# A change to a kernel

A Trainium2 kernel in raw Bass. Each change is traced through the code before it is run; then its result is given, and at the end why.

## The inputs

From the reference program:

~~~python
D_MODEL = 1024
BATCH = 1
SEQ = 512
DEPTH = 1
ATTN_HEADS = 8
ATTN_KV_HEADS = 2
ATTN_HEAD_DIM = 64
Q_PER_KV = ATTN_HEADS // ATTN_KV_HEADS
WINDOW = 128
ATTN_BLOCK = WINDOW
ATTN_WIDTH = ATTN_HEADS * ATTN_HEAD_DIM
KV_WIDTH = ATTN_KV_HEADS * ATTN_HEAD_DIM
HGRN_HEADS = 4
HGRN_KEY_DIM = 128
HGRN_VAL_DIM = 128
HGRN_WIDTH = HGRN_HEADS * HGRN_VAL_DIM
HGRN_KEY_WIDTH = HGRN_HEADS * HGRN_KEY_DIM
HGRN_CHUNK = 32
MIX_WIDTH = ATTN_WIDTH + HGRN_WIDTH
IN_SPLITS = [ATTN_WIDTH, KV_WIDTH, KV_WIDTH, HGRN_KEY_WIDTH, HGRN_KEY_WIDTH, HGRN_WIDTH, HGRN_WIDTH]
IN_WIDTH = sum(IN_SPLITS)
N_GROUPS = 4
EXPERTS_PER_GROUP = 8
N_EXPERTS = N_GROUPS * EXPERTS_PER_GROUP
TOP_K = 2
EXPERT_FF = D_MODEL // 4
NORM_EPS = 1e-6
NEG_INF = -1e30
CTX_LEN = 256
GRID_W = 64
SGU_WIDTH = 1024
SGU_GROUPS = 8
SGU_GROUP_DIM = SGU_WIDTH // SGU_GROUPS
CHUNK = 128
TINY_DIM = 64
ATTN_BLOCK_2 = 128
ROPE_BASE = 10000.0
NA_HEADS = 16
NA_HEAD_DIM = 32
NA_WIDTH = NA_HEADS * NA_HEAD_DIM
def setup_inputs(seed=0):
    out = dict(first_inputs(seed))
    for name, value in second_inputs(seed + 1).items():
        if name != "x":
            out[name + "_2"] = value
    return out
def setup_inputs(seed=0):
    import zlib
    import numpy as np
    out = dict(_drawn_inputs(seed))
    spreads = {}
    factors = {'ln1_pre': 2.955,
     'ln1_post': 3.207,
     'ln2_post': 13.303,
     'attn_out_norm': 3.31,
     'hgrn_lb': 8.0,
     'hgrn_out_norm': 3.701,
     'b_router_group': 8.0,
     'b_router_expert': 3.698,
     'b_in_2': 15.474,
     'sgu_ln_b_2': 82.647,
     'na_rpb_2': 29.793,
     'attn_sinks': 8.0,
     'ctx_2': 25.84,
     'b_ada_2': 3.023,
     'sgu_ln_g_2': 9.554,
     'sgu_b_s_2': 9.303,
     'c_ctx_2': 6.795,
     'tiny_w_o_2': 3.37,
     'b_router_2': 3.001}
    for name, (base, spread) in spreads.items():
        noise = np.random.default_rng([zlib.crc32(name.encode()), seed]).standard_normal(out[name].shape)
        drawn = base * np.exp(spread * noise) if base else spread * noise
        out[name] = __import__('jax').numpy.asarray(drawn.astype(out[name].dtype))
    for name, factor in factors.items():
        out[name] = (out[name] * factor).astype(out[name].dtype)
    return out
~~~

## The kernel

This version passes the check below. Parts that the changes do not touch are left out, as marked.

~~~python
import concourse.bass as bass
from concourse import mybir
from contextlib import ExitStack
F32 = mybir.dt.float32
F32R = mybir.dt.float32r
BF16 = mybir.dt.bfloat16
I32 = mybir.dt.int32
U32 = mybir.dt.uint32
ALU = mybir.AluOpType
ACT = mybir.ActivationFunctionType
AXX = mybir.AxisListType.X
EPS = 1e-6
# ... lines 13 to 24 left out
class Book:
    def __init__(self, make):
        self.make, self.counting, self.sems, self.stages = make, True, {}, []
    def sem(self, name):
        if self.counting:
            return None
        if name not in self.sems:
            self.sems[name] = self.make(name)
        return self.sems[name]
class Stage:
# ... lines 35 to 37 left out
    def up(self, who, *key, by=1):
# ... lines 39 to 43 left out
        return self.book.sem(f"{self.name}_{who}"), by
    def to(self, *key):
# ... lines 46 to 48 left out
        return self.book.sem(f"{self.name}_{who}"), value
class Waits:
    def __init__(self, eng):
        self.eng, self.seen = eng, {}
    def wait_ge(self, sem, value):
        if sem is not None and self.seen.get(id(sem), 0) < value:
            self.eng.wait_ge(sem, value)
            self.seen[id(sem)] = value
# ... lines 57 to 86 left out
def build(nc, a, out):
    ctx = ExitStack()
    with ctx:
# ... lines 90 to 93 left out
        psum = [ctx.enter_context(nc.psum_tensor(f"ps{i}", [128, 512], F32))[:, :] for i in range(8)]
        banks = Ring(book, "bank", psum)
# ... lines 96 to 121 left out
        ident = mem(128)
# ... lines 123 to 207 left out
        def pe_turn(pe, w, st, tag, k, srcs, out, nt=4, order=None):
# ... lines 209 to 211 left out
            for t in range(nt):
                z = pe.transpose(b.ap[:, t * 128:(t + 1) * 128], srcs(t), ident)
            z.then_inc(*st.up("pe", tag, "T", k))
        def sp_weight(sp, w, st, i, src, n, out, order=None):
# ... lines 216 to 279 left out
        def act_first(act, w):
            for i, (dst, src) in enumerate(((vec1, a["vec1"]), (ident, a["ident"]), (vec2, a["vec2"]))):
# ... lines 282 to 307 left out
        def sp_ada(sp, w, n, order=None):
# ... lines 309 to 338 left out
        def pe_ada_fold(pe, w, n, order=None):
# ... lines 340 to 343 left out
            for c in range(4):
                z = pe.transpose(b.ap[:, c * 128:(c + 1) * 128], MS[n % 2][:, c * 128:(c + 1) * 128], ident)
# ... lines 346 to 360 left out
        def dve_diag(dve, w, st, tag, layer, sec, G, need=()):
# ... lines 362 to 365 left out
            for c in range(8):
                col = MOD[:, (sec * 8 + c) * width:(sec * 8 + c) * width + 1]
                dve.tensor_scalar(G[:, c * 128:(c + 1) * 128], ident, col, None, ALU.mult).then_inc(
# ... lines 369 to 842 left out
        def pe_turn1(pe, w, n):
            P = PP[n % 2]
            for hp in range(4):
# ... lines 846 to 849 left out
                for hh in range(2):
                    for part in (0, 1) if n else (1,):
                        z = pe.transpose(b.ap[:, (hh * 2 + part) * 128:(hh * 2 + part + 1) * 128],
                                         P[:, 2 * hp + hh, part * 128:(part + 1) * 128], ident)
# ... lines 854 to 897 left out
        def pe_head(pe, w, h):
# ... lines 899 to 902 left out
            for t in range(4):
                z = pe.transpose(b.ap[:, t * 128:(t + 1) * 128], E3[:, h, t * 128:(t + 1) * 128], ident)
# ... lines 905 to 1036 left out
        def pe_tile_turn(pe, w, st, t, xn, nt=4):
            for half in range(2):
# ... lines 1039 to 1042 left out
                for c in range(4):
                    k = 4 * half + c
                    z = pe.transpose(b.ap[:, c * 128:(c + 1) * 128], xn[:, t, k * 128:(k + 1) * 128], ident)
# ... lines 1046 to 1056 left out
        def pe_tile_major(pe, w, st, t, halves=range(2)):
            for half in halves:
# ... lines 1059 to 1062 left out
                for c in range(4):
                    z = pe.transpose(b.ap[:, c * 128:(c + 1) * 128], ht3[:, 4 * half + c, t * 128:(t + 1) * 128], ident)
# ... lines 1065 to 1182 left out
        def pe_token_major(pe, w, st):
            for t in range(4):
                for half in range(2):
# ... lines 1186 to 1188 left out
                    for c in range(4):
                        z = pe.transpose(b.ap[:, c * 128:(c + 1) * 128], ht3[:, 4 * half + c, t * 128:(t + 1) * 128], ident)
# ... lines 1191 to 1328 left out
        class Experts:
            def __init__(self, tag, E, V, K, S, mask, maskr, weights, H, gu, dn, Y):
# ... lines 1331 to 1347 left out
                if S == E:
                    self.lxg, self.lyb, self.lpb = XG[0:2], YB[2:4], [v[:, 0:512] for v in PBT[0:2]]
                    self.lxb, self.lhb, self.ltb = ([v[:, 0:n] for v in b] for b, n in ((XB, 512), (HB, 128), (TB, 128)))
                else:
                    self.lxg, self.lyb, self.lxb = ([X[:, o + 512 * j:o + 512 * j + 512] for j in range(2)] for o in (0, 1024, 2048))
# ... lines 1353 to 1445 left out
        def pe_loop_tables(pe, w, x):
# ... lines 1447 to 1450 left out
            pe.matmul(b.ap[:, 0:128], bc(x.oe, [128, 128]), ident, start=True, stop=True)
            pe.matmul(b.ap[:, 128:256], bc(x.base, [128, 128]), ident, start=True, stop=True).then_inc(*x.st.up("pe", "tabs"))
# ... lines 1453 to 1498 left out
        def pool_gather(pool, w, x, u):
# ... lines 1500 to 1504 left out
            pool.indirect_dma_start(XG[u % NX], None, x.H, bass.IndirectOffsetOnAxis(ap=GI[:, u:u + 1], axis=0),
                                    bounds_check=1023, oob_is_err=False).then_inc(*x.st.up(f"xg{u % NX}", "xg", u, by=16))
# ... lines 1507 to 1512 left out
        def pe_xrows(pe, w, x, e):
            for v in range(x.V):
# ... lines 1515 to 1518 left out
                w.wait_ge(*x.st.to("xg", u))
                for c in range(4):
                    z = pe.transpose(b.ap[:, c * 128:(c + 1) * 128], XG[u % NX][:, c * 128:(c + 1) * 128], ident)
# ... lines 1522 to 1532 left out
        def sp_expert(sp, w, x, e, parts=range(3)):
# ... lines 1534 to 1592 left out
        def pe_hidden(pe, w, x, e):
# ... lines 1594 to 1597 left out
            for v in range(x.V):
                z = pe.transpose(b.ap[:, v * 128:(v + 1) * 128], HB[e % 2][:, v * 128:(v + 1) * 128], ident)
# ... lines 1600 to 1682 left out
        def act_experts(act, w, x, lo, hi):
            if lo == 0:
                act_xrows(act, w, x, 0)
            for e in range(lo, hi + 1):
                if e < hi:
                    act_gate(act, w, x, e)
                if e < hi and e + 1 < x.E:
                    act_xrows(act, w, x, e + 1)
                if x.V == 1:
                    act_ctx(act, w, e)
        def dve_first_masks(dve, w, x):
            dve_mask(dve, w, x, 0)
            for q in range(NP4):
                if q == 0 and x.V == 1:
                    dve_tokens(dve, w, x, 0, "nt")
                if q + 1 < NP4:
                    dve_mask(dve, w, x, q + 1)
                if q or x.V == 2:
                    dve_tokens(dve, w, x, q, "nt")
        def dve_numbered(dve, w, x):
            dve_counts(dve, w, x)
            dve_ranks(dve, w, x)
            dve_weight_parts(dve, w, x)
        def dve_experts(dve, w, x, L, lo, hi):
            for e in range(lo, hi + 1):
                if e > lo:
                    dve_hidden(dve, w, x, e - 1)
                if e < hi:
                    dve_gate(dve, w, x, e)
                if e == 0:
                    for q in range(NP4):
                        dve_rows(dve, w, x, q)
                    dve_mask(dve, w, x, NP4)
                    if x.V == 2:
                        dve_gate_halves(dve, w, x)
                q = x.pair_at(e) if e < hi else None
                if q is not None:
                    if q + 1 < x.NP:
                        dve_mask(dve, w, x, q + 1)
                    dve_tokens(dve, w, x, q, "nr")
                    dve_rows(dve, w, x, q)
                if e > lo:
                    for v in range(x.V):
                        dve_down(dve, w, x, x.V * (e - 1) + v)
                if x.V == 2 and e in (8, 10, 12, 14):
                    dve_base(dve, w, (e - 8) // 2)
                if e == 1:
                    dve_loop_tables(dve, w, x)
                elif e == 2:
                    dve_loop_tabs(dve, w, x)
                if e == x.F - 3:
                    dve_further_masks(dve, w, x, L)
                if e == x.F - 2:
                    dve_further_tokens(dve, w, x, L)
                if x.V == 1:
                    dve_g2(dve, w, e)
                    dve_ctx(dve, w, e)
        def pool_clear(pool, w, x, need):
            for key in need:
                w.wait_ge(*key)
            pool.memset(XGALL, 0.0).then_inc(*x.st.up("pool", "clear"))
        def pool_experts(pool, w, x, L, lo, hi):
            ahead = NX // x.V
            for u in range(NX if lo == 0 else 0):
                pool_gather(pool, w, x, u)
            for e in range(lo, hi):
                if e + ahead < x.E:
                    for v in range(x.V):
                        pool_gather(pool, w, x, x.V * (e + ahead) + v)
                if e == x.F - 1:
                    pool_further_fetches(pool, w, x, L)
                for v in range(x.V):
                    pool_scatter(pool, w, x, x.V * e + v)
        def sp_experts(sp, w, x, lo, hi):
            for e in range(lo, hi):
                sp_expert(sp, w, x, e)
        class Further:
            def __init__(self, x):
                self.x, self.st = x, stage("f" + x.tag)
            def sem(self, name):
# ... lines 1763 to 1774 stand in the diff
            return i * (2 * KV) + (KV * j + step + 1 + PREV)
        def further_base(dve, x, e, n, at_):
            return dve.tensor_tensor(LTMP[:, 4 * n:4 * n + 4].unsqueeze(2), x.posq[:, :, bass.ds(e, 1)],
                                     bc(at_.unsqueeze(1), [128, 4, 1]), ALU.subtract)
        def further_mask(dve, x, n):
            return dve.tensor_tensor(cut(x.lpb[n], 4), bc(iotaD[:, 0:128].unsqueeze(1), [128, 4, 128]),
                                     bc(LTMP[:, 4 * n:4 * n + 4].unsqueeze(2), [128, 4, 128]), ALU.is_equal)
        def number_at(n):
            return psum[2][:, 8 * n + 16:8 * n + 22]
        def further_number(pe, x, n, e):
            return pe_mm(pe, [(cut(x.lpb[n], 4)[:, t, :], x.RW[:, t, bass.ds(e, 1), :].rearrange("p e j -> p (e j)"))
                              for t in range(4)], number_at(n), check=True)
        def further_place(dve, n):
            return dve.tensor_scalar(LPL[:, n:n + 1], number_at(n)[:, 0:1], HK[:, 0:1], None, ALU.add)
        def further_token(dve, n):
            return dve.tensor_tensor(LIX[n][0], LPL[:, n:n + 1], number_at(n)[:, 1:2], ALU.add)
        def further_start(dve, x, n):
            return dve.tensor_scalar(LIX[n][1], LIX[n][0], float(x.K), x.KH, ALU.mult, ALU.add)
        def further_row(dve, n):
            return dve.tensor_tensor(LROW[:, n:n + 1], LIX[n][1], number_at(n)[:, 2:3], ALU.add)
        def further_up(dve, n):
            return dve.tensor_copy(LIX[n][2], LROW[:, n:n + 1])
        def further_weight(dve, n):
            return dve.tensor_reduce(LIX[n][3], number_at(n)[:, 3:6], AXX, ALU.add)
        def further_result(dve, x, n):
            if x.V == 2:
                return dve.scalar_tensor_tensor(x.lyb[n], psum[6 + n], LIX[n][3], GHV, ALU.mult, ALU.mult)
            return dve.tensor_scalar(x.lyb[n], psum[6 + n], LIX[n][3], None, ALU.mult)
        def further_fetch(pool, x, n):
            return pool.indirect_dma_start(x.lxg[n], None, x.H, bass.IndirectOffsetOnAxis(ap=LIX[n][0], axis=0),
                                           bounds_check=1023, oob_is_err=False)
        def block_expert(eng, x, at_):
            return 0 if book.counting else eng.value_load(x.tab[0:1, at_], min_val=0, max_val=x.E - 1)
        def turns(eng, x):
            return eng.value_load(x.nov[0:1, 0:1], min_val=0, max_val=32)
        def last_user(x, ring_length, n):
            return max(u for u in range(x.V * x.E) if u % ring_length == n)
        def dve_further_masks(dve, w, x, L):
            st = L.st
            w.wait_ge(*x.st.to("tab"))
            w.wait_ge(*x.st.to("tabB"))
            w.wait_ge(*x.st.to("nov"))
            if x.S == x.E:
                w.wait_ge(*x.st.to("nr", x.NP - 1))
            else:
                w.wait_ge(*cb.to("base", 3))
            for n in range(2):
                e = block_expert(dve, x, slice(n, n + 1))
                further_base(dve, x, e, n, x.tabB[:, n:n + 1]).then_inc(*st.up("dve", "base", n))
            for n in range(2):
                w.wait_ge(*st.to("base", n))
                further_mask(dve, x, n).then_inc(*st.up("dve", "P", n))
        def pe_further_numbers(pe, w, x, L):
            st = L.st
            b = banks.turn(st, ("ni",), ("ws",), [2])
            for f in b.free:
                w.wait_ge(*f)
            w.wait_ge(*x.st.to("tab"))
            w.wait_ge(*st.to("P", 1))
            for n in range(2):
                e = block_expert(pe, x, slice(n, n + 1))
                further_number(pe, x, n, e).then_inc(*st.up("pe", "ni", n))
        def dve_further_tokens(dve, w, x, L):
            st = L.st
            w.wait_ge(*st.to("ni", 1))
            for n in range(2):
                further_place(dve, n).then_inc(*st.up("dve", "g0", n))
            for n in range(2):
                w.wait_ge(*st.to("g0", n))
                further_token(dve, n).then_inc(*st.up("dve", "gi", n))
            w.wait_ge(*st.to("gi", 1))
            further_start(dve, x, 0).then_inc(*st.up("dve", "s1"))
            w.wait_ge(*st.to("s1"))
            further_row(dve, 0).then_inc(*st.up("dve", "si"))
            further_weight(dve, 0).then_inc(*st.up("dve", "ws"))
        def pool_further_fetches(pool, w, x, L):
            w.wait_ge(*L.st.to("gi", 1))
            if x.S == x.E:
                for n in range(2):
                    w.wait_ge(*x.st.to("xt", last_user(x, NX, n)))
            else:
                w.wait_ge(*cb.to("base", 3))
            if not book.counting:
                for n in range(2):
                    further_fetch(pool, x, n).then_inc(L.sem(f"xg{n}"), 16)
        def dve_further(dve, w, x, L):
            w.wait_ge(*x.st.to("d", x.S - 1))
            if book.counting:
                return
            n = turns(dve, x)
            sp_, sa, sv = L.sem("pe"), L.sem("act"), L.sem("dve")
            with dve.If(n > 0):
                with dve.Fori(0, n) as i:
                    for j in range(2):
                        m = 1 - j
                        e = block_expert(dve, x, bass.ds(i * 2 + (j + 2), 1))
                        further_base(dve, x, e, j, x.tabB[:, bass.ds(i * 2 + (j + 2), 1)]).then_inc(sv, 1)
                        dve.wait_ge(sv, v_at(i, j, LTM))
                        further_mask(dve, x, j).then_inc(sv, 1)
                        dve.wait_ge(sa, a_at(i, j, LSILU))
                        dve.tensor_tensor(x.lhb[j], x.lhb[j], psum[3 + j][:, 128:256], ALU.mult).then_inc(sv, 1)
                        dve.wait_ge(sp_, p_at(i, j, LHT))
                        dve.tensor_copy(x.ltb[j], psum[5][:, 0:128]).then_inc(sv, 1)
                        further_place(dve, j).then_inc(sv, 1)
                        dve.wait_ge(sv, v_at(i, j, LGP))
                        further_token(dve, j).then_inc(sv, 1)
                        further_start(dve, x, m).then_inc(sv, 1)
                        dve.wait_ge(sv, v_at(i, j, LS1))
                        further_row(dve, m).then_inc(sv, 1)
                        further_weight(dve, m).then_inc(sv, 1)
                        dve.wait_ge(sp_, p_at(i, j, LD))
# ... lines 1886 to 1891 stand in the diff
            w.wait_ge(*x.st.to("h", x.S - 1))
            w.wait_ge(*x.st.to("hte", x.S - 1))
            for u in range(x.V * x.S - 2, x.V * x.S):
                w.wait_ge(*x.st.to("xe", u if x.S == x.E else u + 2))
                w.wait_ge(*x.st.to("y", u))
            if book.counting:
                return
# ... lines 1899 to 1912 stand in the diff
                        pe.wait_ge(L.sem(f"w1{j}"), i * 16 + 16)
                        pe_gate_part(pe, psum[3 + j], x.lxb[j], lambda k: c1[:, k - 4, :], range(4, 8), 0).then_inc(sp_, 1)
# ... lines 1915 to 1920 stand in the diff
                        pe.wait_ge(sv, v_at(i, j, LHTE))
                        pe_down_part(pe, psum[6 + j], x.ltb[j], c2, 0).then_inc(sp_, 1)
        def pe_further_read(pe, x, L):
            if not book.counting:
                pe.wait_ge(L.sem("dve"), turns(pe, x) * (2 * KV) + PREV)
        def act_further(act, w, x, L):
            w.wait_ge(*x.st.to("nov"))
            w.wait_ge(*x.st.to("g", x.S - 1))
            w.wait_ge(*x.st.to("ht", x.S - 1))
            w.wait_ge(*L.st.to("ws"))
            if book.counting:
                return
            n = turns(act, x)
            sp_, sa = L.sem("pe"), L.sem("act")
            with act.If(n > 0):
                with act.Fori(0, n) as i:
                    for j in range(2):
                        act.wait_ge(sp_, p_at(i, j, LXT))
                        act.activation(x.lxb[j], psum[j], ACT.Copy).then_inc(sa, 1)
                        act.wait_ge(sp_, p_at(i, j, LG1))
                        act.activation(x.lhb[j], psum[3 + j][:, 0:128], ACT.Silu).then_inc(sa, 1)
        def pool_further(pool, w, x, L):
            st = L.st
            w.wait_ge(*x.st.to("nov"))
            if x.S == x.E:
                for j in range(2):
                    w.wait_ge(*x.st.to("yo", last_user(x, NY, 2 + j)))
            if not book.counting:
                for j in range(2):
                    pool.indirect_dma_start(x.lyb[j], None, x.H, bass.IndirectOffsetOnAxis(ap=GI[:, 0:1], axis=0),
                                            bounds_check=1023, oob_is_err=False).then_inc(L.sem(f"yo{j}"), 16)
                sp_, sa, sv = L.sem("pe"), L.sem("act"), L.sem("dve")
                n = turns(pool, x)
                with pool.If(n > 0):
                    with pool.Fori(0, n) as i:
                        for j in range(2):
                            pool.wait_ge(sv, v_at(i, j, LGI))
                            pool.sem_inc(L.sem("mark"), 1)
                            further_fetch(pool, x, j).then_inc(L.sem(f"xg{j}"), 16)
                            pool.wait_ge(sv, v_at(i, j, LY))
                            pool.sem_inc(L.sem("mark"), 1)
                            pool.indirect_dma_start(x.Y, bass.IndirectOffsetOnAxis(ap=LIX[j][2], axis=0), x.lyb[j], None,
                                                    bounds_check=1024 * x.K - 1, oob_is_err=False).then_inc(L.sem(f"yo{j}"), 16)
                for name in ("xg0", "xg1", "yo0", "yo1"):
                    pool.wait_ge(L.sem(name), n * 16 + 16)
                    pool.sem_inc(L.sem("mark"), 1)
            if x.S == x.E:
                for u in range(x.V * x.E - NY, x.V * x.E):
                    w.wait_ge(*x.st.to("yo", u))
                w.wait_ge(*x.st.to("xg", x.V * x.E - 1))
            pool.sem_inc(*st.up("pool", "over"))
        def sp_further_load(sp, x, L, fw, q, j, e):
            src = (x.gu[bass.ds(e, 1), 0], x.gu[bass.ds(e, 1), 1], x.dn[bass.ds(e, 1)])[q]
            sp.dma_start(fw[3 * j + q].ap, src.rearrange("a p n -> (a p) n")).then_inc(L.sem(f"w{q}{j}"), 16)
        def sp_further_first(sp, x, L, fw):
            sp.sem_inc(L.sem("pe"), PRE)
            sp.sem_inc(L.sem("dve"), PREV)
            n = turns(sp, x)
            with sp.If(n > 0):
                for j in range(2):
                    e = block_expert(sp, x, slice(j, j + 1))
                    for q in range(3):
                        for f in fw[3 * j + q].free:
                            sp.wait_ge(*f)
                        sp_further_load(sp, x, L, fw, q, j, e)
            return n
        def sp_further_rest(sp, x, L, fw, n):
            with sp.If(n > 1):
                with sp.Fori(0, n - 1) as i:
                    for j in range(2):
                        e = block_expert(sp, x, bass.ds(i * 2 + (j + 2), 1))
                        for q, step in enumerate((LG0, LG1, LD)):
                            sp.wait_ge(L.sem("pe"), p_at(i, j, step))
                            sp_further_load(sp, x, L, fw, q, j, e)
        def sp_further(sp, w, x, L):
            fw = [ring.turn(L.st, ("w", q), ("over",)) for q in range(6)]
            w.wait_ge(*x.st.to("tab"))
            w.wait_ge(*x.st.to("nov"))
            if book.counting:
                return
            n = sp_further_first(sp, x, L, fw)
            sp_further_rest(sp, x, L, fw, n)
            with sp.If(n > 0):
                for q in range(3):
                    for j in range(2):
                        sp.wait_ge(L.sem(f"w{q}{j}"), n * 16)
                        sp.sem_inc(L.sem("mark"), 1)
        def sp_further_among(sp, w, x, L):
            fw = [ring.turn(L.st, ("w", q), ("over",)) for q in range(6)]
            for s in fw:
                ring.until[s.at] = []
            w.wait_ge(*x.st.to("tab"))
            w.wait_ge(*x.st.to("nov"))
            n = 0 if book.counting else sp_further_first(sp, x, L, fw)
            for s in fw:
                for f in s.free:
                    w.wait_ge(*f)
            sp_expert(sp, w, x, x.S)
            sp_expert(sp, w, x, x.S + 1, (0, 1))
            if not book.counting:
                sp_further_rest(sp, x, L, fw, n)
# ... lines 2022 to 2028 stand in the diff
            w.wait_ge(*L.st.to("over"))
            for k in range(x.K // 2):
                done = x.V * (x.E - x.K + 2 * k + 2)
                for u in range(done - NY, done):
                    w.wait_ge(*x.st.to("yo", u))
                for t in range(4):
                    s = ring.turn(st, ("rows", t, k), ("summed", t, k) if k % 2 else ("acc", t, 1 if k == 0 else 5 if t < 2 else 4))
                    for f in s.free:
                        w.wait_ge(*f)
                    sp.dma_start(s.ap, rows[t * 128:(t + 1) * 128, 2048 * k:2048 * k + 2048]).then_inc(*s.up())
        def dve_result_row(dve, w, st, t, r, last):
            s = ring.of(st, "rows", t, r // 2)
            w.wait_ge(*s.landed)
            w.wait_ge(*last)
            dve.tensor_tensor(acc3[:, t, :], acc3[:, t, :], s.ap[:, 1024 * (r % 2):1024 * (r % 2) + 1024], ALU.add).then_inc(
                *st.up("dve", "acc", t, r))
        def dve_result_rows(dve, w, x, st, k):
            for t in range(4):
                for i in range(2 if k == 0 or t < 2 else 1):
                    r = 2 * k + i
                    dve_result_row(dve, w, st, t, r, st.to("acc", t, r - 1 if i else 1) if r else st.to("base", t))
        def pe_results(pe, w, x, st):
            bs = {}
            for t in range(4):
                for half in range(2):
                    b = bs[t, half] = banks.turn(st, ("sum", t, half), ("x", t, half), [2 * t + half])
                    for f in b.free:
                        w.wait_ge(*f)
                s = ring.of(st, "rows", t, 1)
                w.wait_ge(*s.landed)
                for half in range(2):
                    for i in range(2):
                        c = 1024 * i + 512 * half
                        z = pe.matmul(bs[t, half].ap, ident, s.ap[:, c:c + 512], start=i == 0, stop=False)
                z.then_inc(*st.up("pe", "summed", t, 1))
            for t in (2, 3):
                s = ring.of(st, "rows", t, 2)
                w.wait_ge(*s.landed)
                for half in range(2):
                    z = pe.matmul(bs[t, half].ap, ident, s.ap[:, 1024 + 512 * half:1536 + 512 * half], start=False, stop=False)
                z.then_inc(*st.up("pe", "fifth", t))
            for t in range(4):
                s = ring.of(st, "rows", t, 3)
                w.wait_ge(*s.landed)
                for half in range(2):
                    for i in range(2):
                        c = 1024 * i + 512 * half
                        z = pe.matmul(bs[t, half].ap, ident, s.ap[:, c:c + 512], start=False, stop=i == 1)
                    z.then_inc(*st.up("pe", *(("summed", t, 3) if half else ("half", t))))
        xa = Experts("a", 32, 1, 2, 32, m1v, M1, w1v, H1, a["egu1"], a["ed1"], Y1)
        fa = Further(xa)
        ca = stage("ca")
        RES1 = [2, 3, NS + 5, NS + 6]
        CX, HCS = NS + 3, NS + 4
        def sp_more(x, at, until):
            ring.order.insert(at[0], at[1])
            ring.until[at[1]] = until
        CTXJ, CTXS = [13, 14, 4, 11, 12], [4, 5, NS + 7, NS + 8, NS + 7]
        def sp_ctx(sp, w, c):
            i = CTXJ[c]
            s = ring.turn(w2, ("cw", i), ("ctx", i), [CTXS[c]])
            for f in s.free:
                w.wait_ge(*f)
            sp.dma_start(s.ap[:, 0:width2(i)], SRC2[i]).then_inc(*s.up())
        def sp_xa(sp, w):
            for i in (3, 4):
                sp_more(xa, (NS + i - 3, NS + i), [(w1, ("mm", 10, 1))])
            for i in (0, 1, 2):
                sp_more(xa, (NS + i + 2, NS + i), [(n2, ("hrows", 3)), (n2, ("tm", 3, 1)), (xa.st, ("xg", 0))])
            sp_more(xa, (NS + 2, NS + 10), [(n2, ("w", 3))])
            sp_more(xa, (NS + 6, NS + 9), [(n2, ("hrows", 3)), (n2, ("tm", 3, 1)), (xa.st, ("xg", 0))])
            for e in range(xa.E):
                sp_expert(sp, w, xa, e)
                if e == 5:
                    ring.order.remove(CX)
                    ring.order.remove(HCS)
                if e == 8:
                    s = ring.turn(nc_, ("ctx",), ("xn", 1), [CX])
                    for f in s.free:
                        w.wait_ge(*f)
# ... lines 2109 to 2233 left out
        def act_l2(act, w):
# ... lines 2235 to 2270 left out
            act.activation(cut(TWO[64:72, :], 8), bc(ident[64:72, 64:72].unsqueeze(2), [8, 8, 128]), ACT.Copy).then_inc(
# ... lines 2272 to 2491 left out
        def pe_ta_turned(pe, w):
            for q in range(2):
# ... lines 2494 to 2497 left out
                for t in range(4):
                    z = pe.transpose(b.ap[0:64, t * 128:(t + 1) * 128], RO[q][:, t * 64:(t + 1) * 64], ident)
                z.then_inc(*ta.up("pe", "q", q))
        def pe_ta_ready(pe, w, half):
# ... lines 2502 to 2505 left out
            for g in range(4):
                z = pe.transpose(b.ap[:, g * 128:(g + 1) * 128], WSQ[:, 4 * half + g, :], ident)
# ... lines 2508 to 2519 left out
        def pe_ta_turns(pe, w, k):
# ... lines 2521 to 2524 left out
            for c in range(6):
                bb = b1 if c < 4 else b2
                z = pe.transpose(bb.ap[:, c % 4 * 128:(c % 4 + 1) * 128], PBUF[k % 3][:, c * 128:(c + 1) * 128], ident)
# ... lines 2528 to 2536 left out
        def pe_ta_total(pe, w):
# ... lines 2538 to 2541 left out
            for t in range(4):
                z = pe.transpose(b.ap[0:64, t * 128:(t + 1) * 128], TO[:, t * 64:(t + 1) * 64], ident)
# ... lines 2544 to 2851 left out
        def pe_turns(pe, w, n, rs):
            for r in rs:
# ... lines 2854 to 2857 left out
                for k in range(4):
                    z = pe.transpose(b.ap[:, k * 128:(k + 1) * 128], P8[4 * (n % 2) + r][:, k * 128:(k + 1) * 128], ident)
# ... lines 2860 to 2885 left out
        def pe_value_rows(pe, w, gs):
            for g in gs:
# ... lines 2888 to 2891 left out
                for c in range(4):
                    z = pe.transpose(b.ap[:, c * 128:(c + 1) * 128], VT[:, c, 128 * g:128 * g + 128], ident)
# ... lines 2894 to 2922 left out
        def pe_part(pe, w, n):
            b_, j, step = part(n)
            i, js = 15 + b_, slice(j * 128, (j + 1) * 128)
            if step < 2:
                q = step
# ... lines 2928 to 2937 left out
            else:
                half = step - 2
# ... lines 2940 to 2949 left out
        def act_gate_a(act, w, n):
            b_, j, step = part(n)
            i, c = 15 + b_, 2 * b_ + j
            if step == 1:
# ... lines 2954 to 2958 left out
        def act_split(act, w, n):
            b_, j, step = part(n)
            if j and step < 2:
                act_hi(act, w, w2, 16 + b_, step, W2S, 2048)
        def dve_gate_a(dve, w, n):
            b_, j, step = part(n)
            c = 2 * b_ + j
            if step == 3:
# ... lines 2967 to 2970 left out
        def dve_split_rest(dve, w, n):
            b_, j, step = part(n)
            if j and step in (1, 2):
                dve_lo(dve, w, w2, 16 + b_, step - 1, W2S, 2048)
# ... lines 2975 to 3337 left out
        def sp_xb(sp, w):
            sp_more(xb, (3, NS + 10), [(sh, ("d", 3, 1)), (xb.st, ("part", 2)), (xb.st, ("xg", 0))])
            for i, at_ in enumerate((6, 7, 8, NS + 9)):
                sp_more(xb, (i + 3, at_), [(n3, ("hrows", 3)), (n3, ("tm", 3, 1)), (sh, ("gu", 1, 1)), (xb.st, ("xg", 0))])
# ... lines 3342 to 3506 left out
def _lay(i):
# ... lines 3508 to 3530 left out
    o["ident"] = np.eye(128, dtype=f)
# ... lines 3532 to 3617 left out
~~~

## The check

Each version is built for the chip and then run in the instruction-level simulator with its race detector on. The run must end, and the outputs must be finite and agree with the reference within bounds. A version can fail by a data race, a semaphore race, a deadlock, NaN or inf, wrong values, a read of memory that it has not written, or a refusal by the build. The simulator fills memory that was never written with NaN and refuses most reads of bytes that still belong to an earlier tile.

## Change 1, to the kernel above

~~~diff
--- before.py
+++ after.py
@@ -1763,12 +1763,12 @@
                 return book.sem("mark" if name == "mark" else f"l{self.x.tag}_{name}")
             def slots(self):
                 return [ring.of(self.st, "w", q).ap for q in range(6)]
-        KP, KA, KV, PRE, PREV = 6, 2, 11, 13, 1
-        LXT, LG0, LG1, LNI, LHT, LD = range(6)
+        KP, KA, KV, PRE, PREV, AHEAD = 6, 2, 11, 13, 1, 3
+        LG0, LG1, LNI, LXT, LHT, LD = range(6)
         LXE, LSILU = range(2)
         LTM, LP, LH, LHTE, LGP, LGI, LS1, LSI, LWS, LUP, LY = range(11)
         def p_at(i, j, step):
-            return i * (2 * KP) + (KP * j + step + 1 + PRE)
+            return i * (2 * KP) + (KP * j + step + 1 + PRE + AHEAD - (KP if step == LXT else 0))
         def a_at(i, j, step):
             return i * (2 * KA) + (KA * j + step + 1)
         def v_at(i, j, step):
@@ -1886,6 +1886,10 @@
                         dve.wait_ge(L.sem(f"yo{j}"), i * 16 + 16)
                         further_up(dve, j).then_inc(sv, 1)
                         further_result(dve, x, j).then_inc(sv, 1)
+        def further_turn(pe, x, j):
+            for c in range(4):
+                z = pe.transpose(psum[j][:, c * 128:(c + 1) * 128], x.lxg[j][:, c * 128:(c + 1) * 128], ident)
+            return z
         def pe_further(pe, w, x, L):
             w.wait_ge(*x.st.to("nov"))
             w.wait_ge(*L.st.to("ws"))
@@ -1899,14 +1903,12 @@
             n = turns(pe, x)
             sp_, sa, sv = L.sem("pe"), L.sem("act"), L.sem("dve")
             fw = L.slots()
+            pe.wait_ge(L.sem("xg0"), 16)
+            further_turn(pe, x, 0).then_inc(sp_, AHEAD)
             with pe.If(n > 0):
                 with pe.Fori(0, n) as i:
                     for j in range(2):
                         c0, c1, c2 = cut(fw[3 * j], 4), cut(fw[3 * j + 1], 4), cut(fw[3 * j + 2], 2)
-                        pe.wait_ge(L.sem(f"xg{j}"), i * 16 + 16)
-                        for c in range(4):
-                            z = pe.transpose(psum[j][:, c * 128:(c + 1) * 128], x.lxg[j][:, c * 128:(c + 1) * 128], ident)
-                        z.then_inc(sp_, 1)
                         pe.wait_ge(L.sem(f"w0{j}"), i * 16 + 16)
                         pe.wait_ge(sa, a_at(i, j, LXE))
                         pe_gate_part(pe, psum[3 + j], x.lxb[j], lambda k: c0[:, k, :], range(4), 0).then_inc(sp_, 1)
@@ -1915,6 +1917,8 @@
                         e = block_expert(pe, x, bass.ds(i * 2 + (j + 2), 1))
                         pe.wait_ge(sv, v_at(i, j, LP))
                         further_number(pe, x, j, e).then_inc(sp_, 1)
+                        pe.wait_ge(L.sem(f"xg{1 - j}"), i * 16 + 16 * (j + 1))
+                        further_turn(pe, x, 1 - j).then_inc(sp_, 1)
                         pe.wait_ge(sv, v_at(i, j, LH))
                         pe.transpose(psum[5][:, 0:128], x.lhb[j], ident).then_inc(sp_, 1)
                         pe.wait_ge(L.sem(f"w2{j}"), i * 16 + 16)
@@ -2022,7 +2026,7 @@
             parts = [(x.S + 1, 2)] + [(x.S + 2, i) for i in range(3)] + [(x.S + 3, i) for i in range(3)]
             for k, (e, i) in enumerate(parts):
                 if k < 6 and not book.counting:
-                    sp.wait_ge(L.sem("pe"), n * (2 * KP) + (KP * (k // 3) + (LG0, LG1, LD)[k % 3] + 1 + PRE - 2 * KP))
+                    sp.wait_ge(L.sem("pe"), n * (2 * KP) + (KP * (k // 3) + (LG0, LG1, LD)[k % 3] + 1 + PRE + AHEAD - 2 * KP))
                 sp_expert(sp, w, x, e, (i,))
         def sp_results(sp, w, x, L, st):
             rows = x.Y.rearrange("(p k h) d -> p (k h d)", k=x.K, h=2)
~~~

### Trace

1. The diff, in order.
 - Constants: `AHEAD = 3` is new. PE steps are renumbered `LG0, LG1, LNI, LXT, LHT, LD` = 0..5. `p_at` adds 3, and subtracts 6 for `LXT`. Semaphore touched: `L.sem("pe")`.
 - New `further_turn(pe, x, j)`: four transposes of `x.lxg[j]` into `psum[j]`, columns 0..511.
 - `pe_further`: before the `If`, wait `xg0` >= 16, one turn for j=0, `then_inc(sp_, AHEAD)`. The turn at the head of each block goes.
 - In the block, after `further_number`: wait `xg{1-j}` >= `i*16 + 16*(j+1)`, turn `1-j`, `+1`.
 - `sp_further_among`: its wait gains `AHEAD`.

2. The count of `L.sem("pe")`. SP adds `PRE` = 13, PE adds 3, so the base is 16. Each block then adds LG0, LG1, LNI, LXT, LHT, LD in program order, six, equal to `KP`.
 - Block (0,0): LG0 reaches 17, and `p_at(0,0,LG0)` = 0+1+13+3 = 17. LG1 18, LNI 19, the turn 20, LHT 21, LD 22. `p_at(0,0,LHT)` = 21 and `p_at(0,0,LD)` = 22.
 - The turn at 20 is for j=1: `p_at(0,1,LXT)` = 6+4+16-6 = 20. Equal.
 - Block (0,1): LG0 23, its turn 26 for j=0 of trip 1. `p_at(1,0,LXT)` = 12+4+16-6 = 26. Equal.
 - Trip 5, j=1: `p_at(5,1,LXT)` = 60+6+4+16-6 = 80. The actual value is 16+60+4 = 80.
 - First: `p_at(0,0,LXT)` = 14. The count jumps to 16.

3. Can the wait for 14 pass without the first turn? SP's 13 and PE's 3 have no printed order. 13 alone is below 14, and 3 alone is below 14. The next PE increment, LG0, stands behind `pe.wait_ge(sa, a_at(i, j, LXE))`, which needs this very ACT copy. So exactly both increments are required, in either order. The previous 13+1 had the same need.

4. The waits in `sp_further_among`. With n=0 the targets are 4 + (1, 2, 6, 7, 8, 12) = 5, 6, 10, 11, 12, 16. SP's own 13 satisfies the first five, and the 3 alone satisfies none of them. The sixth needs 16, so it needs the first turn to happen even when n=0. That turn stands before `with pe.If(n > 0)`, and its `xg0` comes from `pool_further_fetches`, which is not conditional on n. The printed PE waits ahead of it name work up to expert `S-1` plus `xe` of expert `S`, not the weight part that SP withholds. With n=1, k=0 gives 17, the actual LG0 of (0,0); k=5 gives 28 = 16+12, the last LD. Sound.

5. Which fetch does each turn take?
 - Before the loop: `xg0` >= 16 is the initial fetch, block 0.
 - (0,0): `xg1` >= 16, the initial fetch, block 1.
 - (0,1): `xg0` >= 32, the fetch that Pool issues at (0,0), whose indices are for block 2, wanted at (1,0).
 - (i,0): `xg1` >= 16i+16. (i,1): `xg0` >= 16i+32.
 - Last trip, i=n-1, j=1: `xg0` >= 16n+16. Pool issues 1+n fetches on `xg0`, total 16(n+1). Reached exactly.

6. Does that new wait in (i,1) close a cycle? Pool's fetch (i,0) needs `LGI` of (i,0). DVE reaches it after `LHTE`, which needs PE's LHT of (i,0), already issued before block (i,1). Pool must earlier pass `LY` of (i-1,1), which follows PE's LD of (i-1,1). No cycle on that side. In (i,0), the turn for j=1 asks only for a fetch made at (i-1,1). PE's LNI needs DVE's mask, which comes before DVE's wait for SiLU. ACT goes LXE(i,0), SiLU(i,0), LXE(i,1), and PE's order LG0, LG1, LNI, turn feeds it in that sequence.

7. Can two fetches on one `xg` semaphore mix? The next fetch into `lxg[0]` after (i,0) is (i+1,0). It waits for `LGI` of (i+1,0), which follows LHT of (i+1,0), later on PE than the turn in (i,1). For j=1, fetch (i,1) stands behind LHT of (i,1), and its buffer was turned in (i,0). One in flight at a time, and no buffer is overwritten while PE reads it.

8. `psum[1-j]` is now written one block early, so its reader must be done. The reader is ACT's copy `x.lxb[j], psum[j]` of the preceding block. In (i,j) PE has already waited `a_at(i,j,LXE)`, which is one ACT copy later than the copy from `psum[1-j]`. The Trainium skill gives ScalarE a strict FIFO queue; moreover the semaphore value 4i+2j+1 cannot be reached unless all those ACT increments have come. Bank `psum[1-j]` is free. For the gate of (i,j), banks 3+j are different.

9. ACT's copy may run earlier: does it overwrite `lxb[j]` under the gate matmuls? LXE(i,j) follows the turn for (i,j), placed after both gate parts of the block in between; the previous gates on `lxb[j]` are one block further back. The Trainium skill has MATMULs complete in program order, so the turn's increment covers them.

10. The extra last turn, and the single one at n=0, leave unread data in `psum[0]`. For n>=1 that turn precedes LD(n-1,1), then DVE's `LY`, Pool's last scatter, `yo1` and `over`, so `lxg[0]` is released after the read. For n=0 nothing printed ties `over` to PE's read; most later overwriters of `XG` or of `X` are on left-out lines, and PE's later products come after it in order. Later PE writes to bank 0 are in order too. Rows an out-of-range index skips keep earlier contents; whether any part of `X` was never written before a fetch is also on left-out lines.

11. Operands: SBUF into PSUM, same shapes and `ident` as the removed code. One item is new: a TensorE instruction with an increment of 3. The Trainium skill's summary says compute semaphores go by 1. The printed lines show `by=` amounts only on DMAs and larger ones on `sem_inc`; none settles whether the build takes 3 on a transpose. This remains a small risk.

12. Forecast: no printed line yields an early pass or a cycle. The riskiest access is the early write of `psum[1-j]`, closed by `pe.wait_ge(sa, a_at(i, j, LXE))`; the remaining doubts are the increment of 3 and the n=0 turn. The change should pass.

Verdict before the run: it passes the check (chance of passing: 77 in 100).

### Result

The version failed with a data race.

~~~text
RaceCondition: Single-core race (core 0)
WRITE(arena_49) without proper synchronization with prior op READ(arena_49) which is PE instruction #2871, but this WRITE is only synchronized with PE instructions through #2870. The current op is SDMA packets on HWDGE queue of Activation (qActDynamicHW) engines 0 (#9 on engine 0).
Prior Instruction I-3565 :  PE Matmult wait:S[la_xg0]>=16 out=[dt.float32@ps0_set:[[512, 128], [1, 128]]] in=[dt.float32@arena_49_set+31232:[[53000, 128], [1, 128]], dt.float32@arena_49_set+43928:[[53000, 128], [1, 128]]] start_tensor_calc=True stop_tensor_calc=True is_transpose=True tile_size=(128, 128) tile_position=(0, 0) 
Current Instruction I-13636 : ACT DMACopy wait:S[fa_pool]>=1 out=[dt.float32@arena_49_set+43536:[[53000, 1], [1, 1216]]] in=[dt.float32@in_bin_row_set:[[1216, 1], [1, 1216]]] queue=qActDynamicHW mode=Copy oob_is_err=True cce_op=AluOpType.bypass single_packet=False ant_dge_precooked=True  update:S[l2_bin]+=16
~~~

## Trying a fix

Step 10 found it: at n=0 nothing ties `over`, the message's `fa_pool` >= 1, to PE #2871, the first transpose of the unconditional turn. Pool must count that turn. Step 4's five n=0 waits, met by 13 alone, also leave PE's 3 unordered; here PE first waits for `PRE`.

~~~diff
--- before.py
+++ after.py
@@ -1904,4 +1904,5 @@
             sp_, sa, sv = L.sem("pe"), L.sem("act"), L.sem("dve")
             fw = L.slots()
+            pe.wait_ge(sp_, PRE)
             pe.wait_ge(L.sem("xg0"), 16)
             further_turn(pe, x, 0).then_inc(sp_, AHEAD)
@@ -1966,4 +1967,6 @@
                             pool.indirect_dma_start(x.Y, bass.IndirectOffsetOnAxis(ap=LIX[j][2], axis=0), x.lyb[j], None,
                                                     bounds_check=1024 * x.K - 1, oob_is_err=False).then_inc(L.sem(f"yo{j}"), 16)
+                pool.wait_ge(L.sem("pe"), n * (2 * KP) + (PRE + AHEAD))
+                pool.sem_inc(L.sem("mark"), 1)
                 for name in ("xg0", "xg1", "yo0", "yo1"):
                     pool.wait_ge(L.sem(name), n * 16 + 16)
~~~

Pool now waits for 12n + 16, the exact final count, so `over` follows every turn, also at n=0. PE's 3 follows SP's 13, so the low waits in `sp_further_among` count increments that precede it. The new risk is a cycle through left-out work: PE now needs SP's 13 at n=0 too, but n>0 already needed it, and Pool already followed PE's blocks there. A later overwriter of `X` or bank 0 that nothing orders after PE's turn would still show. Chance of passing: 77 in 100.

The patched version passed the check.

The run confirms that Pool's wait before `over` removes the reported race; the patched version was not run on a chip. It cures the fault: the target 12n + 16 includes the first turn at n=0. `pe.wait_ge(sp_, PRE)` is not part of that cure. Given up: for every n, PE's first turn no longer runs ahead of SP's 13, and at n=0 `over` waits for that turn.

## Why change 1 failed

The rule comes from the message: a write needs an ordering after an earlier read of the same bytes. Before the change each turn of this loop stood inside `with pe.If(n > 0)`, where LD, `LY`, `yo1` and `over` follow it, so n=0 had no such read. The message does not print n: that the run had n=0 is inferred, because for n>=1 the same chain orders `over` after the first turn. The placement of `XG[0]` in `arena_49` is also on left-out lines.

On a chip nothing orders the two either, but at n=0 ACT's copy of `psum[0]` is inside its own `If`, so the disturbed result is discarded: by the printed code, only the checker objects (not run).

The trace in hindsight. Step 10 went wrong. It wrote "For n=0 nothing printed ties `over` to PE's read", and then let it go because most overwriters were out of view and "PE's later products come after it in order". Without a wait on PE's read or on a later PE increment, PE order protects only against PE; here it says nothing about a DMA waiting on `over`.

The printed tail shows what `over` stood for: `for name in ("xg0", "xg1", "yo0", "yo1")` drains the fetches and scatters of the `lxg` and `lyb` buffers, and `pool.sem_inc(*st.up("pool", "over"))` comes after it. Step 12 counted a new reader of `x.lxg[0]` on the n=0 path as a small doubt instead of as the leading fault.

The recounts in steps 2, 4 and 5 hold. Step 4 checked only whether the n=0 waits can be met, not whether PE's uncounted 3 is ordered against those that SP's 13 meets; the patched version orders it. Step 11's doubt about an increment of 3 did not come true: the build took it.

To carry over. When a read is hoisted out of a conditional, take the path where the condition is false and check that whatever lets the buffer be overwritten is ordered after that read, not only after the DMA that filled it.
